# A change to a kernel

A Trainium2 kernel in raw Bass. Each change is traced through the code before it is run; then its result is given, and at the end why.

## The inputs

From the reference program:

~~~python
D_MODEL = 2048
BATCH = 1
SEQ = 256
DEPTH = 1
DEC_BATCH = 8
DEC_SEQ = 4
PAST_LEN = 256
PAGE_SIZE = 128
A_WIDTH = D_MODEL
A_GROUPS = 8
A_GROUP_DIM = A_WIDTH // A_GROUPS
CHUNK = 128
N_HEADS = 16
KV_HEADS = 4
HEAD_DIM = 128
Q_PER_KV = N_HEADS // KV_HEADS
ROPE_DIM = HEAD_DIM // 4
ROPE_THETA = 500000.0
CMP_BLOCK = 32
SLC_BLOCK = 64
CMP_PER_SLC = SLC_BLOCK // CMP_BLOCK
N_SELECT = 8
WINDOW = 512
Q_BLOCK = 128
SCALE = HEAD_DIM ** -0.5
N_GROUPS = 4
EXPERTS_PER_GROUP = 8
N_EXPERTS = N_GROUPS * EXPERTS_PER_GROUP
TOP_K_IN_GROUP = 2
EXPERT_DIM = 256
EPS = 1e-6
NEG = -1e30
FORCE_BONUS = 1e4
Q_COLS = N_HEADS * HEAD_DIM
KV_COLS = KV_HEADS * HEAD_DIM
IN_COLS = 2 * A_WIDTH + Q_COLS + 6 * KV_COLS + 3 * N_HEADS + 2 * D_MODEL
kernel_name = 'hybrid_gmlp_nsa_hmoe_step'
~~~

The reference program's inputs, by name, type and shape:

~~~text
x_prompt: float32 [1, 256, 2048]
x_sample: float32 [8, 4, 2048]
cache_k_cmp: float32 [1, 20, 128, 4, 128]
cache_v_cmp: float32 [1, 20, 128, 4, 128]
cache_k_slc: float32 [1, 20, 128, 4, 128]
cache_v_slc: float32 [1, 20, 128, 4, 128]
state_k_win: float32 [1, 8, 256, 4, 128]
state_v_win: float32 [1, 8, 256, 4, 128]
page_table: int32 [8, 2]
g_mix: float32 [1, 2048]
w_in: float32 [1, 2048, 13360]
a_ln_g: float32 [1, 2048]
a_ln_b: float32 [1, 2048]
a_w_s: float32 [1, 8, 128, 128]
a_b_s: float32 [1, 8, 128]
cmp_pe_k: float32 [1, 32, 128]
cmp_w1_k: float32 [1, 32, 128, 128]
cmp_w2_k: float32 [1, 128, 128]
cmp_pe_v: float32 [1, 32, 128]
cmp_w1_v: float32 [1, 32, 128, 128]
cmp_w2_v: float32 [1, 128, 128]
w_pa: float32 [1, 2048, 2048]
w_pb: float32 [1, 2048, 2048]
w_o: float32 [1, 2048, 2048]
g_ffn: float32 [1, 2048]
w_rg: float32 [1, 2048, 4]
b_rg: float32 [1, 4]
w_re: float32 [1, 2048, 32]
b_re: float32 [1, 32]
w_gate: float32 [1, 32, 2048, 256]
w_up: float32 [1, 32, 2048, 256]
w_down: float32 [1, 32, 256, 2048]
g_final: float32 [2048]
~~~

## The kernel

This version passes the check below. Parts that the changes do not touch are left out, as marked.

~~~python
from contextlib import ExitStack
import numpy as np
import concourse.bass as bass
from concourse import mybir
F32 = mybir.dt.float32
F32R = mybir.dt.float32r
I32 = mybir.dt.int32
U32 = mybir.dt.uint32
ALU = mybir.AluOpType
ACT = mybir.ActivationFunctionType
AX_X = mybir.AxisListType.X
ds = bass.ds
P = 128
D = 2048
KT = D // P
SEQ, DB, DT = 256, 8, 4
NS = DB * DT
TOK = SEQ + NS
ROWS = (P, P, NS)
# ... lines 20 to 31 left out
NE = NG * EPG
ED = 256
CAP = 64
MAXCH = -(-TOK // CAP)
NOVF = 2 * TOK // CAP
NITEM = NE + NOVF
# ... lines 38 to 98 left out
def bcast(ap, shape):
    return ap.broadcast_to(shape)
# ... lines 101 to 105 left out
    def link(self, ins):
        ins.then_inc(self.sem, 1)
        self.n += 1
        self.eng.wait_ge(self.sem, self.value())
def apart(eng, sem, value, passed):
    if not (isinstance(value, int) and value <= 0):
        eng.wait_ge(sem, value)
        eng.sem_inc(passed, 1)
# ... lines 114 to 117 left out
        per = chain.n - start
# ... lines 119 to 135 left out
def build(nc, a, outs, cap_debug=None):
    (y_prompt, y_sample, o_kcp, o_vcp, o_ksp, o_vsp, o_kwp, o_vwp,
     o_kcs, o_vcs, o_kss, o_vss, o_kws, o_vws, o_vchunk) = outs
    with ExitStack() as ctx:
        def sb(name, shape, dt=F32):
            return ctx.enter_context(nc.sbuf_tensor(name, shape, dt))
# ... lines 142 to 145 left out
        ypair_d = nc.dram_tensor("ypair_d", (2 * TOK, D), F32, kind="Internal").ap()
# ... lines 147 to 150 left out
        END = W0 + 4 * 8 * 256 + 1024
        base = -(-nc.sbuf_base // 32) * 32
        mem = sb("mem", [P, END])
        def rounded(name, shape, col):
            return nc.alloc_sbuf_tensor_at(name, shape, F32R, offset=base + 4 * col)
        hT = mem[:, H0:Q0].rearrange("p (k t) -> p k t", k=KT)
        qT = mem[:, Q0:Q0 + KT * TOK].rearrange("p (k t) -> p k t", k=KT)
        v_tok = mem[:, U0:U0 + 3 * D].rearrange("p (t c) -> p t c", t=3)
        uT = mem[:, U0 + 3 * D:K0].rearrange("p (k t) -> p k t", k=KT)
        kv = mem[:, K0:W0].rearrange("p (t c) -> p t c", t=3)
        ring = mem[:, W0:W0 + 4 * 8 * 256].rearrange("p (s k c) -> p s k c", s=4, k=8)
        rowsT = mem[:, U0:U0 + 18 * 512].rearrange("p (j n) -> p j n", j=CB)
        w1 = mem[:, Q0:Q0 + CB * P].rearrange("p (j e) -> p j e", j=CB)
        kx = mem[:, U0:U0 + 2 * 2048].rearrange("p (b t c) -> p b t c", b=2, t=4)
        vx = mem[:, U0 + 4096:U0 + 8192].rearrange("p (b t c) -> p b t c", b=2, t=4)
        kxT = mem[:, U0 + 8192:U0 + 8192 + 2048].rearrange("p (h c) -> p h c", h=KVH)
        mT = mem[:, K0:K0 + KT * TOK].rearrange("p (k t) -> p k t", k=KT)
        ln_g = mem[:, K0:K0 + D]
        ln_b = mem[:, K0 + D:K0 + 2 * D]
        ws_raw = mem[:, K0 + 4096:K0 + 5120].rearrange("p (g j) -> p g j", g=AG)
        wsT = mem[:, K0 + 5120:K0 + 6144].rearrange("p (g j) -> p g j", g=AG)
        sbias = mem[:, K0 + 6144:K0 + 6144 + AG * TOK].rearrange("p (g t) -> p g t", g=AG)
        wss_raw = mem[0:NS, K0 + 8448:K0 + 8704].rearrange("p (g j) -> p g j", g=AG)
        wssT = mem[0:NS, K0 + 8704:K0 + 8960].rearrange("p (g j) -> p g j", g=AG)
        PIECE = 4 * 2 * ED
        staging = [mem[:, Q0 + PIECE * q:Q0 + PIECE * (q + 1)] for q in range(6)]
        X0 = Q0 + 6 * PIECE
        xg = mem[0:CAP, X0:X0 + D]
        g_ffn = mem[:, X0:X0 + D]
        SP0 = K0
        split = [rounded(f"split{n}", [P, 2, PIECE], SP0 + 2 * PIECE * n) for n in range(4)]
        y_sb = mem[:, SP0 + 8 * PIECE:SP0 + 8 * PIECE + D // 2]
        halves = mem[:, SP0 + 8 * PIECE + D // 2:SP0 + 8 * PIECE + D // 2 + 2 * ED]
        S0 = SP0 + 8 * PIECE
# ... lines 185 to 194 stand in the diff
        HALF_K = KT // 2
        XT0 = END
        h_lo = rounded("h_lo", [P, KT, TOK], H0)
        h_hi = rounded("h_hi", [P, KT, TOK], XT0)
        u_lo = rounded("u_lo", [P, KT, TOK], U0 + 3 * D)
# ... lines 200 to 208 left out
        out_hi = [[(0, rounded(f"out_hi{u}", [P, 8, 256], at))] for u, at in
                  enumerate((K0 + KT * TOK, K0 + KT * TOK + 2048, Q0 + 4 * PIECE, Q0 + 5 * PIECE))]
# ... lines 211 to 255 left out
        hn_at = [[mem[:, o + D * t:o + D * (t + 1)] for t in range(3)] for o in (U0, W0)]
# ... lines 257 to 274 left out
        rs = sb("rs", [P, 12, 3])
# ... lines 276 to 279 left out
        posn = sb("posn", [P, 3, NE])
        posn2 = kT[:].rearrange("p b h t -> p (b h t)")[:, 1440:1536].rearrange("p (t e) -> p t e", t=3)
        slotf = sb("slotf", [P, 3, 2])
        ss_o = sb("ss_o", [P, 3, 2 * 4])
        in_item = sb("in_item", [P, 6])
# ... lines 285 to 290 stand in the diff
        def c_(name, rows=P):
            o, w = CONSTS[name]
            return cst[0:rows, o:o + w]
        ident = c_("ident")
        ps = ctx.enter_context(nc.psum_tensor("ps", [P, 8, 512], F32))
        def score_parts(b):
            for c, (w, at, wide) in enumerate(((0, 0, P), (1, 0, P), (0, 1, 2 * P), (1, 1, 2 * P), (0, 0, NCB), (1, 0, NCB))):
# ... lines 298 to 304 left out
        S = {}
        for n in ("x_in consts_in small_in_in w_aux_in w1_in cols_turned ln_in ws_in ptab_in "
                  "page_in0 page_in1 page_in2 page_in3 kx_in0 kx_in1 vx_in0 vx_in1 gate_out gate_in h2_out yp_in0 yp_in1 yp_in2 "
# ... lines 308 to 310 left out
                  "squares rstd_sq normed tp_full tp_free tp_act "
# ... lines 312 to 314 left out
                  "q_staged v_staged s_full sc_ready p_exp p_ready pt_full pt_act pt_dve pv_done o_ev "
                  "kx_ev_act kx_ev_dve vcs_full o_rows oT_full qp_ready t_full tsc_ready tp_exp tp_ready tpt_full tpt_act tpt_dve tpv_done to_ev "
                  "pool_init v_ev v_ready u_ev sp_full sp_done "
                  "ws_masked w_hi w_lo x_hi x_lo m_ev_act m_ev_dve wo_ev zsq lg_full lg_done rank_full rank_done "
# ... lines 319 to 325 stand in the diff
        block = ctx.enter_context(nc.Block())
        N_STORES_KV = 6 + 4 + 2 * DB
        N_STORES_A = N_STORES_KV + 1
        KV_IT, Q_IT, V_IT, U_IT, M_IT, O_IT = 6, 4, 4, 4, 8, 4
# ... lines 330 to 348 left out
        def load_x(eng):
            for t in range(2):
                eng.dma_start(xt[:, t, :], a["x_prompt"][0, t * P:(t + 1) * P, :]).then_inc(s.x_in, 16)
            eng.dma_start(xt[0:NS, 2, :], a["x_sample"].rearrange("b t d -> (b t) d")).then_inc(s.x_in, 16)
# ... lines 353 to 359 left out
        def _(sp):
            load_x(sp)
            def load(it, u, src, col):
# ... lines 363 to 365 left out
                sp.dma_start(ring[:, u], src[:, 8 * h:8 * h + 8, ds(col, 256)]).then_inc(w_sems[u], 16)
# ... lines 367 to 390 left out
            def load_piece(e, q, done):
                if q < 4:
                    for c, view in enumerate((wg, wu)):
                        sp.dma_start(staging[q][:, c * 4 * ED:(c + 1) * 4 * ED],
                                     view[:, ds(e, 1), 4 * q:4 * q + 4].rearrange("p a k f -> p (a k f)")).then_inc(done, 16)
                else:
                    sp.dma_start(staging[q], wd[:, ds(e, 1), q - 4].rearrange("p a f -> p (a f)")).then_inc(done, 16)
            sp.wait_ge(s.m_ev_dve, 2 * M_IT)
            sp.wait_ge(s.stores_a, 16 * N_STORES_A)
            sp.dma_start(g_ffn, a["g_ffn"][0].partition_broadcast(P)).then_inc(s.gain_in, 16)
            for q in range(4):
                load_piece(0, q, piece_sems[q])
            sp.wait_ge(s.w_used, 4 * IT_END)
            for q in range(4, 6):
                load_piece(0, q, piece_sems[q])
            def experts(j):
                for b in range(2):
                    e = j * 2 + b
                    for q in range(6):
# ... lines 410 to 412 left out
                        if isinstance(e, int) and e == 0:
                            apart(sp, s.lo_done, q + 1, s.sp_passed)
                        else:
                            apart(sp, s.lo_done, before(e - 1, q) + 1, s.sp_passed)
                        load_piece(e + (1 if q < 4 else 0), q, piece_sems[q])
            loop(sp, None, NE // 2, experts, last=True)
            sp.wait_ge(s.ids_ready, 1)
            n_ovf = sp.value_load(ovf_e[0:1, NOVF:NOVF + 1], min_val=0, max_val=NOVF)
            with sp.If(n_ovf > 0):
                with sp.Fori(0, n_ovf) as o:
                    apart(sp, s.o_free, o + 1, s.sp_passed)
# ... lines 424 to 437 stand in the diff
                sp.dma_start(dst, fin[t][0:ROWS[t]]).then_inc(s.stores_s, 16)
            sp.wait_ge(s.stores_s, 48)
            sp.wait_ge(s.stores_a, 16 * N_STORES_A)
            sp.wait_ge(s.stores_g, 32)
        @block.gpsimd
        def _(pool):
# ... lines 444 to 447 left out
            pool.dma_start(rb[:, 0:NG], a["b_rg"][0].partition_broadcast(P)).then_inc(s.ptab_in, 16)
            pool.dma_start(rb[:, NG:], a["b_re"][0].partition_broadcast(P)).then_inc(s.ptab_in, 16)
            pool.wait_ge(s.normed, 3)
            for n, cache in enumerate(("cache_k_cmp", "cache_v_cmp")):
                rows = a[cache].rearrange("l n t h d -> t (l n) (h d)")
                def pages(i, n=n, rows=rows):
                    for b in range(PB):
# ... lines 455 to 458 left out
                        page = pool.value_load(ptab[0:1, ds(i * PB + b, 1)], min_val=0, max_val=a[cache].shape[1] - 1)
                        pool.dma_start(page_rows[:, b], rows[:, ds(page, 1)].rearrange("p a c -> p (a c)")).then_inc(page_sems[b], 16)
# ... lines 461 to 472 left out
            def keys_in(i, b):
                pages = pages_of(i, b)
                apart(pool, s.kxT_full, i * 8 + 4 * (b - 1), s.pool_passed)
                for u in range(2):
                    pool.dma_start(kx[:, b, u], ks[:, ds(pages[u], 1)].rearrange("p a c -> p (a c)")).then_inc(kx_sems[b], 16)
                pool.dma_start(kx[:, b, 2:4], kw[:, ds(i * 2 + b, 1)].rearrange("p a u c -> p (a u) c")).then_inc(kx_sems[b], 16)
            def values_in(i, b):
                pages = pages_of(i, b)
                apart(pool, s.tpv_done, i * 2 + (b - 1), s.pool_passed)
                for u in range(2):
                    pool.dma_start(vx[:, b, u], vs[:, ds(pages[u], 1)].rearrange("p a c -> p (a c)")).then_inc(vx_sems[b], 16)
                pool.dma_start(vx[:, b, 2:4], vw[:, ds(i * 2 + b, 1)].rearrange("p a u c -> p (a u) c")).then_inc(vx_sems[b], 16)
# ... lines 485 to 494 left out
            nc.gpsimd.memset(wss_raw, 0.0).then_inc(s.pool_init, 1)
            pool.dma_start(ws_raw, a["a_w_s"][0].rearrange("g i j -> i g j")).then_inc(s.ws_in, 16)
            pool.wait_ge(s.pool_init, 1)
# ... lines 498 to 500 left out
            for t in range(2):
                pool.dma_start(sbias[:, :, t * P:(t + 1) * P], a["a_b_s"][0].partition_broadcast(P)).then_inc(s.ln_in, 16)
            for b in range(DB):
                pool.dma_start(sbias[:, :, SEQ + DT * b:SEQ + DT * b + DT], a["a_b_s"][0, :, 0:DT].partition_broadcast(P)).then_inc(s.ln_in, 16)
            pool.dma_start(ln_g, a["a_ln_g"][0].partition_broadcast(P)).then_inc(s.ln_in, 16)
            pool.dma_start(ln_b, a["a_ln_b"][0].partition_broadcast(P)).then_inc(s.ln_in, 16)
# ... lines 507 to 511 left out
            pool.wait_ge(s.normed, 6)
            nc.gpsimd.memset(xg, 0.0).then_inc(s.pool_init, 1)
            pool.wait_ge(s.ids_ready, 1)
            pool.wait_ge(s.h2_out, 48)
            pool.wait_ge(s.pool_init, 2)
            def fetch(item, copied, n, arrived):
                nc.gpsimd.tensor_copy(idx_in[:], slots[0:CAP, ds(item, 1), 0:1].rearrange("p a k -> p (a k)")).then_inc(copied, 1)
# ... lines 519 to 522 left out
            def scatter(item, copied, n, done):
                nc.gpsimd.tensor_copy(idx_out[:], slots[:, ds(item, 1), 1:2].rearrange("p a k -> p (a k)")).then_inc(copied, 1)
                apart(pool, copied, n, s.pool_passed)
                pool.indirect_dma_start(out=ypair_d.rearrange("n (h c) -> (n h) c", h=2), out_offset=bass.IndirectOffsetOnAxis(ap=idx_out[:, 0:1], axis=0),
                                        in_=y_sb, in_offset=None,
                                        bounds_check=4 * TOK - 1, oob_is_err=False).then_inc(done, 16)
            fetch(0, s.idx_ready, 1, s.xg_in)
            nc.gpsimd.tensor_scalar(slots[:, :, 1], slots[:, :, 1], c_("half"), None, ALU.add).then_inc(s.pool_init, 1)
            pool.wait_ge(s.pool_init, 3)
            pool.wait_ge(s.xg_in, 16)
            pool.wait_ge(s.xt_done, 1)
            fetch(1, s.idx_ready, 2, s.xg_in)
            def items(j):
                for b in range(2):
                    e = j * 2 + b
                    if not (isinstance(e, int) and e >= NE - 2):
                        apart(pool, s.xg_in, (e + 2) * 16, s.pool_passed)
                        apart(pool, s.xt_done, e + 2, s.pool_passed)
# ... lines 541 to 543 left out
            def y_rows_out(e):
                apart(pool, s.y_out, e * 16, s.pool_passed)
                apart(pool, s.y_act, e + 1, s.pool_passed)
# ... lines 547 to 549 left out
            pool.wait_ge(s.y_out, 16 * NE)
            n_ovf = pool.value_load(ovf_e[0:1, NOVF:NOVF + 1], min_val=0, max_val=NOVF)
            with pool.If(n_ovf > 0):
                with pool.Fori(0, n_ovf) as o:
                    fetch(o + NE, s.o_idx, o * 2 + 1, s.o_xg)
                    apart(pool, s.o_ya, o + 1, s.pool_passed)
# ... lines 556 to 561 stand in the diff
            act.dma_start(cst[:], a["consts"]).then_inc(s.consts_in, 16)
            act.dma_start(small_in[0:KT, 0], a["g_mix"][0].rearrange("(k p) -> k p", p=P)).then_inc(s.small_in_in, 16)
            act.dma_start(small_in[:, 1], a["cmp_pe_k"][0]).then_inc(s.small_in_in, 16)
            act.dma_start(small_in[:, 2], a["cmp_pe_v"][0]).then_inc(s.small_in_in, 16)
            act.dma_start(w2[:, 0], a["cmp_w2_k"][0]).then_inc(s.w_aux_in, 16)
            act.dma_start(w2[:, 1], a["cmp_w2_v"][0]).then_inc(s.w_aux_in, 16)
            def sum_squares(which, t, wait_sem, value):
                if wait_sem is not None:
                    act.wait_ge(wait_sem, value)
                after(act, s.squares, 3 * which + t + (SQ_O if which == 2 else 0))
                A(squares_at[which][0:ROWS[t]], xt[0:ROWS[t], t, :], ACT.Square, accum_out=ss[0:ROWS[t], t:t + 1]).then_inc(s.squares, 1)
            act.wait_ge(s.x_in, 48)
            act.wait_ge(s.dve_init, 1)
            for t in range(3):
                sum_squares(0, t, None, 0)
            act.wait_ge(s.squares, 3)
            A(rstd[:], ss[:], ACT.Sqrt, bias=epsb[:, 0:1], scale=1.0 / D).then_inc(s.rstd_sq, 1)
            act.wait_ge(s.normed, 3)
            act.dma_start(wbr, w_view[:, :, C_BR:C_BR + 48]).then_inc(s.small_in_in, 16)
            def round_slot(slots, u, arrived):
                act.wait_ge(w_sems[u], arrived)
                for k0, hi in slots[u]:
                    ins = nc.scalar.copy(hi[:], ring[:, u, k0:k0 + hi.shape[1]])
                ins.then_inc(s.w_hi, 1)
            for t in range(3):
                act.wait_ge(s.tp_free, 3 + 4 * (t + 1))
                rows = slice(t * P, t * P + ROWS[t])
                nc.scalar.copy(hkv_hi[:, :, rows], hT[:, :, rows]).then_inc(s.x_hi, 1)
            for u in range(4):
                round_slot(ring_hi, u, 16)
            def kv_even(i):
# ... lines 593 to 597 left out
                nc.scalar.copy(kv_cols_at[0], ps[:, 0:2, 0:TOK]).then_inc(s.kv_ev_act, 1)
# ... lines 599 to 603 left out
                nc.scalar.copy(kv[0:NS, 2, ds(i * 512, 256)], part).then_inc(s.kv_ev_act, 1)
# ... lines 605 to 610 left out
            act.wait_ge(s.dve_init, 2)
            for t in range(3):
                r = ROWS[t]
                for c, src in enumerate((1, 2, 0)):
                    A(gbr[0:r, t, :, c], ps[0:r, 0, t * 48:(t + 1) * 48].rearrange("p (h c) -> p h c", c=3)[:, :, src], ACT.Sigmoid).then_inc(s.br_done, 1)
# ... lines 616 to 630 left out
            for n in range(2):
# ... lines 632 to 637 left out
                A(dst[:, :, 1], src[:, :, 1], ACT.Gelu_apprx_tanh).then_inc(s.cmp_hid, 1)
            def x_rounded(hi, src, half):
                k = slice(HALF_K * half, HALF_K * (half + 1))
                nc.scalar.copy(hi[:, k], src[:, k]).then_inc(s.x_hi, 1)
# ... lines 642 to 647 left out
            def q_even(i):
# ... lines 649 to 653 left out
                nc.scalar.copy(qT[:, ds(i * 4, 2), :], ps[:, 0:2, 0:TOK]).then_inc(s.q_ev_act, 1)
# ... lines 655 to 664 left out
            def heads(kh, last):
                for g in range(GQ):
# ... lines 667 to 671 left out
                    nc.scalar.copy(pT[:, 0:4 * P], ps[:, 4]).then_inc(s.pt_act, 1)
            exps(0, 0)
            kv_heads(act, None, heads)
            def keys_left(n):
                for h in (2, 3):
                    act.wait_ge(s.kxT_full, n * 4 + (h + 1))
                    nc.scalar.copy(kxT[:, h], ps[:, 5 + h % 3]).then_inc(s.kx_ev_act, 1)
# ... lines 679 to 688 left out
            def sample(i):
                for b in range(2):
# ... lines 691 to 694 left out
                    nc.scalar.copy(tpT, ps[:, 2]).then_inc(s.tpt_act, 1)
# ... lines 696 to 707 left out
            def v_act(i):
                for b in range(2):
                    round_ahead(i + IT_V, b, 0)
                    act.wait_ge(s.w_used, chunk_done(i + IT_V, b))
                    A(cols_at[b][:], ps[:, 3 * b:3 * b + 2, 0:TOK], ACT.Gelu_apprx_tanh).then_inc(s.v_ev, 1)
# ... lines 713 to 715 left out
            A(rstd[:], mv[:, :, 1], ACT.Sqrt, bias=epsb[:, 0:1]).then_inc(s.rstd_sq, 1)
            def u_act(i):
                for b in range(2):
# ... lines 719 to 722 left out
                    A(uT[:, ds(i * 4 + 2 * b, 2), :], ps[:, 3 * b:3 * b + 2, 0:TOK], ACT.Gelu_apprx_tanh).then_inc(s.u_ev, 1)
# ... lines 724 to 739 left out
            def gates(first):
                def body(j):
                    for b in range(2):
# ... lines 743 to 748 left out
                        A(sig[:, b], ps[:, 0:2, 0:TOK], ACT.Sigmoid).then_inc(s.m_ev_act, 1)
# ... lines 750 to 762 left out
            def w_o_rounded(i):
                for b in range(2):
                    w_rounded(i + 2 * M_IT + 1, 2 * b, True)
                    act.wait_ge(s.w_used, chunk_done(i + IT_O, b))
                    nc.scalar.copy(cols_at[b][:], ps[:, 3 * b:3 * b + 2, 0:TOK]).then_inc(s.v_ev, 1)
# ... lines 768 to 770 left out
            def chunk_squares(n, arrived, done):
                act.wait_ge(s.wo_ev, arrived)
                for t in range(3):
                    r = ROWS[t]
                    act.wait_ge(s.squares, done + t)
                    A(kcT[0:r, 0:256], xt[0:r, t, ds(n * 256, 256)], ACT.Square, accum_out=ss_o[0:r, t, ds(n, 1)]).then_inc(s.squares, 1)
# ... lines 777 to 779 left out
            act.wait_ge(s.dve_init, 3)
            A(rstd[:], ss[:], ACT.Sqrt, bias=epsb[:, 0:1], scale=1.0 / D).then_inc(s.rstd_sq, 1)
            def round_weights(slot, q, arrived, n, done):
                act.wait_ge(arrived, n)
                nc.scalar.copy(split[slot][:, 0], staging[q]).then_inc(done, 1)
# ... lines 785 to 787 left out
            for t in range(3):
                r = ROWS[t]
                for k4 in range(4):
                    n = 4 * t + k4
                    if n in h2_by_act:
                        act.wait_ge(s.tp_full, T_FFN + n + 1)
                        nc.scalar.copy(hT[:, 4 * k4:4 * k4 + 4, t * P:t * P + r],
# ... lines 795 to 797 left out
            for t in range(3):
                A(g8[:, t, 0:NG], lg[:, t, 0:NG], ACT.Exp, bias=rs[:, 0, t:t + 1], accum_out=rs[:, 1, t:t + 1]).then_inc(s.lg_done, 1)
            act.wait_ge(s.zsq, 2)
            A(rs[:, 3], rs[:, 2], ACT.Exp).then_inc(s.lg_done, 1)
# ... lines 802 to 809 left out
            def rows_hi(b, full, n, done):
                act.wait_ge(full, n)
                nc.scalar.copy(xgT[b][:, :, 0], ps[:, 0:2].rearrange("p n (k c) -> p (n k) c", c=CAP)).then_inc(done, 1)
            def hidT_hi(bank, full, n, done):
                act.wait_ge(full, n)
                nc.scalar.copy(hidT[:, 0, :, CAP:2 * CAP], ps[:, bank, 0:2 * CAP].rearrange("p (f c) -> p f c", f=2)).then_inc(done, 1)
# ... lines 816 to 822 stand in the diff
            act.wait_ge(s.h2_out, 48)
            act.wait_ge(s.lg_full, 3)
            round_weights(2, 2, piece_sems[2], 32, s.hi_done)
            round_weights(3, 3, piece_sems[3], 32, s.hi_done)
            rows_hi(0, s.xt_done, 1, s.xgh_done)
            piece_hi(0, 0, 0)
            piece_hi(0, 0, 1)
            rows_hi(1, s.xt_done, 2, s.xgh_done)
            def item(j):
                for b in range(2):
# ... lines 833 to 840 left out
                    A(hgate, ps[0:CAP, 2 + b, 0:ED], ACT.Silu).then_inc(s.hg_done, 1)
# ... lines 842 to 849 left out
                    if not (isinstance(e, int) and e >= NE - 2):
                        rows_hi(b, s.xt_done, e + 3, s.xgh_done)
# ... lines 852 to 854 left out
            with act.If(n_ovf > 0):
                with act.Fori(0, n_ovf) as o:
# ... lines 857 to 859 left out
                            act.wait_ge(s.o_used, o * 6 + (q - 3))
                        round_weights(q % 4, q, s.o_w, (o + 1) * 160, s.o_hi)
                    halves_left(2, s.o_used, o * 6 + 4, s.fold_in)
                    act.wait_ge(s.fold_done, o + (NE + 1))
# ... lines 864 to 873 stand in the diff
        def _(dve):
            ch = Chain(dve, s.dve_chain)
            V = nc.vector
            link = ch.link
            V.memset(epsb[:], EPS)
            V.memset(ss[:], 1.0).then_inc(s.dve_init, 1)
            V.memset(ss_o[:], 1.0)
            V.memset(gsm[:], 0.0)
            V.memset(gbr[:], 0.0).then_inc(s.dve_init, 1)
# ... lines 883 to 887 left out
            def evac(out, in_, gain=None):
# ... lines 889 to 893 left out
                else:
                    V.tensor_tensor(out, src, gain, ALU.mult).then_inc(s.tp_free, 1)
# ... lines 896 to 899 left out
            def norm(which, sq_value):
# ... lines 901 to 903 left out
                for t in range(3):
                    r = ROWS[t]
                    V.tensor_scalar(hn[t][0:r], xt[0:r, t, :], rstd[0:r, t:t + 1], None, ALU.mult).then_inc(s.normed, 1)
# ... lines 907 to 943 left out
            def kv_rows(i):
# ... lines 945 to 947 left out
                V.tensor_copy(kv[0:NS, 2, ds(i * 512 + 256, 256)], part).then_inc(s.kv_ev_dve, 1)
# ... lines 949 to 967 left out
            dve.sem_inc(s.roped, 1)
            dve.wait_ge(s.br_done, 9)
            link(V.tensor_tensor(gbr[:, :, :, 2], gbr[:, :, :, 2], bcast(c_("anyvalid").unsqueeze(2), [P, 3, NH]), ALU.mult))
            dve.sem_inc(s.gates_done, 1)
# ... lines 972 to 976 left out
            dve.sem_inc(s.kT_ready, 1)
            for n in range(2):
# ... lines 979 to 981 left out
                def pages(i, n=n, pe_b=pe_b):
                    for b in range(PB):
                        dve.wait_ge(s.page_T, n * PAGES + (i * PB + (b + 1)))
                        V.tensor_tensor(rowsT[:, :, ds(i * (PB * 16) + b * 16, 16)],
                                        ps[:, 6 + b % 2].rearrange("p (a j) -> p j a", j=CB), pe_b, ALU.add).then_inc(s.page_ev, 1)
                loop(dve, ch, PAGES // PB, pages)
                for t in range(2):
                    dve.wait_ge(s.tp_full, tp[0] + 1)
                    V.tensor_tensor(rowsT[:, :, (16 + t) * 16:(17 + t) * 16],
                                    ps[:, 6 + tp[0] % 2].rearrange("p (a j) -> p j a", j=CB), pe_b, ALU.add).then_inc(s.tp_free, 1)
# ... lines 992 to 1009 left out
            def rope_q(i, b):
# ... lines 1011 to 1014 left out
                V.tensor_tensor(turned, turned, sinb, ALU.mult).then_inc(s.rot_done, 1)
                dve.wait_ge(s.rot_done, i * 4 + (2 * b + 1))
                V.tensor_tensor(q2, q2, turned, ALU.add).then_inc(s.rot_done, 1)
            def q_odd(i):
# ... lines 1019 to 1027 left out
                V.tensor_copy(qT[:, ds(i * 4 + 2, 2), :], ps[:, 3:5, 0:TOK]).then_inc(s.q_ev_dve, 1)
# ... lines 1029 to 1034 left out
            dve.sem_inc(s.q_ready, 1)
# ... lines 1036 to 1040 left out
            def maxima(n, b):
# ... lines 1042 to 1047 left out
                V.tensor_scalar(st[:, 6:12], st[:, 0:6], -SCALE, None, ALU.mult).then_inc(s.sc_ready, 1)
# ... lines 1049 to 1059 left out
            def leave(n, b):
                apart(dve, s.pv_done, n + 1, s.dve_passed)
                V.tensor_copy(qT[:, ds(n, 1), 0:SEQ].rearrange("p a t -> p (a t)"), ps[:, 6 + b, 0:SEQ]).then_inc(s.o_ev, 1)
            def stage_q(kh):
                V.tensor_copy(q_st, qT[:, ds(kh * GQ, GQ), 0:SEQ]).then_inc(s.q_staged, 1)
# ... lines 1065 to 1099 left out
            def keys_left(n):
                for h in (0, 1):
                    dve.wait_ge(s.kxT_full, n * 4 + (h + 1))
                    V.tensor_copy(kxT[:, h], ps[:, 5 + h % 3]).then_inc(s.kx_ev_dve, 1)
            def sample_maxima(n, b):
# ... lines 1105 to 1108 left out
                V.tensor_scalar(st[:, 3:6], st[:, 0:3], -SCALE, None, ALU.mult).then_inc(s.tsc_ready, 1)
            def sample_weigh(n, b):
# ... lines 1111 to 1116 left out
                V.tensor_scalar(tpr[:, b, 576:608], tpr[:, b, 576:608], st[:, 2:3], None, ALU.mult).then_inc(s.tp_ready, 1)
# ... lines 1118 to 1120 left out
            def out_left(n):
                dve.wait_ge(s.oT_full, n + 1)
                own = ps[:, 4, P:2 * P].rearrange("p (h c) -> p h c", h=KVH)[:, :, 0:16].rearrange("p h (g t) -> p h g t", g=GQ)
                V.tensor_copy(qT[:, :, ds(n * DT + SEQ, DT)].rearrange("p (h g) t -> p h g t", h=KVH), own).then_inc(s.to_ev, 1)
# ... lines 1125 to 1149 left out
            def v_rows(i, b):
# ... lines 1151 to 1153 left out
                V.tensor_copy(v_tok[0:NS, 2, ds(i * 512 + b * 256, 256)], part).then_inc(s.kv_ev_dve, 1)
# ... lines 1155 to 1176 left out
            dve.sem_inc(s.rstd_sq, 1)
# ... lines 1178 to 1192 left out
            dve.sem_inc(s.v_ready, 1)
            dve.wait_ge(s.u_ev, 2 * U_IT)
            for k in range(KT):
# ... lines 1196 to 1198 left out
                V.tensor_tensor(uT[:, k, :], uT[:, k, :], t_, ALU.mult).then_inc(s.sp_done, 1)
# ... lines 1200 to 1208 left out
            def merge(first):
                def body(j):
                    for b in range(2):
# ... lines 1212 to 1222 left out
                        dve.sem_inc(s.m_ev_dve, 1)
# ... lines 1224 to 1242 left out
            def o_rows_in(i, b):
# ... lines 1244 to 1248 left out
                V.tensor_tensor(x1_, x1_, part, ALU.add).then_inc(s.wo_ev, 1)
# ... lines 1250 to 1254 left out
            V.tensor_reduce(ss[:], ss_o[:], AX_X, ALU.add).then_inc(s.dve_init, 1)
            dve.wait_ge(s.gain_in, 16)
            dve.wait_ge(s.rstd_sq, 4)
            link(V.reciprocal(rstd[:], rstd[:]))
            for t in range(3):
                r = ROWS[t]
                V.scalar_tensor_tensor(out=hn_at[1][t][0:r].rearrange("p (k q) -> p k q", k=KT), in0=xt[0:r, t, :].rearrange("p (q k) -> p k q", k=KT),
                                       scalar=rstd[0:r, t:t + 1], in1=g_ffn[0:r].rearrange("p (q k) -> p k q", k=KT),
                                       op0=ALU.mult, op1=ALU.mult).then_inc(s.normed, 1)
# ... lines 1264 to 1272 left out
            def rest_of_weights(slot, q, hi, n, done):
                dve.wait_ge(hi, n)
                V.tensor_tensor(split[slot][:, 1], staging[q], split[slot][:, 0].bitcast(F32), ALU.subtract).then_inc(done, 1)
# ... lines 1276 to 1290 left out
            dve.sem_inc(s.zsq, 1)
# ... lines 1292 to 1305 left out
            dve.sem_inc(s.zsq, 1)
# ... lines 1307 to 1310 left out
            V.tensor_tensor(selm[:], oh[:, :, 0], oh[:, :, 1], ALU.add).then_inc(s.rank_done, 1)
# ... lines 1312 to 1323 left out
            for sh in (1, 2, 4, 8, 16):
                nxt = 3 - cur
                V.tensor_copy(novf[:, nxt, 0:sh], novf[:, cur, 0:sh])
                link(V.tensor_tensor(novf[:, nxt, sh:], novf[:, cur, sh:], novf[:, cur, 0:NE - sh], ALU.add))
# ... lines 1328 to 1331 left out
            link(V.tensor_tensor(ovf_cmp, bcast(incl.unsqueeze(1), [P, NOVF, NE]),
                                 c_("ovf_no").rearrange("p (o e) -> p o e", o=NOVF), ALU.is_le))
            link(V.tensor_reduce(ovf_ef[:, 0:NOVF], ovf_cmp, AX_X, ALU.add))
# ... lines 1335 to 1337 left out
            for t in range(3):
                ins = V.tensor_copy(posn[0:ROWS[t], t], ps[0:ROWS[t], 1, t * NE:(t + 1) * NE])
            link(ins)
            link(V.scalar_tensor_tensor(out=excl, in0=excl, scalar=float(CAP), in1=c_("base")[:, 0:NE], op0=ALU.mult, op1=ALU.subtract))
            link(V.tensor_scalar(excl, excl, float((NE - 1) * CAP), None, ALU.add))
            link(V.tensor_scalar(posn2[:], posn[:], float(CAP), None, ALU.is_ge))
            link(V.tensor_tensor(posn2[:], posn2[:], bcast(excl.unsqueeze(1), [P, 3, NE]), ALU.mult))
            link(V.tensor_tensor(posn[:], posn[:], bcast(c_("base")[:, 0:NE].unsqueeze(1), [P, 3, NE]), ALU.add))
            link(V.tensor_tensor(posn[:], posn[:], posn2[:], ALU.add))
            for k in range(2):
                link(V.tensor_tensor(posn2[:], posn[:], oh[:, :, k], ALU.mult))
                link(V.tensor_reduce(slotf[:, :, k], posn2[:], AX_X, ALU.add))
            link(V.tensor_tensor(item_off, bcast(slotf[:].rearrange("p t k -> p (t k)").unsqueeze(2), [P, 6, NITEM]),
                                 bcast(c_("base").unsqueeze(1), [P, 6, NITEM]), ALU.subtract))
            link(V.tensor_scalar(item_hot, item_off, float(CAP), None, ALU.is_lt))
# ... lines 1353 to 1363 stand in the diff
            link(V.scalar_tensor_tensor(out=slots[:].rearrange("p i c -> p c i"), in0=held, scalar=-1.0, in1=empty, op0=ALU.add, op1=ALU.add))
            dve.sem_inc(s.ids_ready, 1)
            def piece_lo(e, b, q):
                if q > 5:
# ... lines 1368 to 1370 left out
                rest_of_weights((6 * b + q) % 4, q, s.hi_done, before(e, q) + 1, s.lo_done)
# ... lines 1372 to 1380 left out
            for q in range(2, 4):
                rest_of_weights(q, q, s.hi_done, q + 1, s.lo_done)
# ... lines 1383 to 1386 left out
            def item(j):
                for b in range(2):
# ... lines 1389 to 1393 left out
                    V.tensor_tensor(hid, hgate, ps[0:CAP, 2 + b, ED:2 * ED], ALU.mult).then_inc(s.hid_done, 1)
# ... lines 1395 to 1403 left out
            with dve.If(n_ovf > 0):
                with dve.Fori(0, n_ovf) as o:
                    rows_lo(0, s.o_xgh, o + 1, s.o_xgT)
                    for q in range(6):
                        rest_of_weights(q % 4, q, s.o_hi, o * 6 + (q + 1), s.o_lo)
# ... lines 1409 to 1436 stand in the diff
            T = nc.tensor.transpose
            tp = [0]
            def group(parts):
                n = tp[0]
# ... lines 1441 to 1452 left out
            def norm_T(which, then=None):
                hn, base = hn_at[which], 3 * which
                for t in range(3):
                    pe.wait_ge(s.normed, base + t + 1)
                    for k4 in range(4):
                        group([(q * P, hn[t][0:ROWS[t], (4 * k4 + q) * P:(4 * k4 + q + 1) * P]) for q in range(4)])
# ... lines 1459 to 1512 left out
            for n in range(2):
# ... lines 1514 to 1533 left out
                if n == 0:
                    M(ps[:, 2, 0:288], w2[:, 0], hidcT[:, 0], start=True, stop=True).then_inc(s.kc_full, 1)
# ... lines 1536 to 1614 left out
            def keys_T(n, b, heads):
                for h in heads:
# ... lines 1617 to 1620 left out
                    ins.then_inc(s.kxT_full, 1)
# ... lines 1622 to 1720 left out
            for k in range(KT):
# ... lines 1722 to 1725 left out
                M(ps[:, k % 2, SEQ:TOK], v_tok[0:NS, 2, k * P:(k + 1) * P], wssT[:, g, :], start=True, stop=True).then_inc(s.sp_full, 1)
# ... lines 1727 to 1763 left out
            assert tp[0] == T_FFN
            for t in range(3):
                r = ROWS[t]
                pe.wait_ge(s.normed, 3 + t + 1)
# ... lines 1768 to 1781 left out
            for t in range(3):
                r = ROWS[t]
                for j in range(t):
                    M(ps[0:r, 1, t * NE:(t + 1) * NE], c_("ones")[:, 0:r], selm[:, j], start=(j == 0), stop=False)
                M(ps[0:r, 1, t * NE:(t + 1) * NE], c_("before", r)[:, 0:r], selm[0:r, t], start=(t == 0), stop=True)
            for t in range(3):
                r = ROWS[t]
                ins = M(ps[:, 1, 96:128], c_("ones", r), selm[0:r, t], start=(t == 0), stop=(t == 2))
            ins.then_inc(s.rank_full, 1)
            pe.wait_ge(s.rank_done, 2)
# ... lines 1792 to 1798 stand in the diff
            def rows_T(done):
                for k in range(KT):
                    ins = T(ps[:, k // 8, (k % 8) * CAP:(k % 8 + 1) * CAP], xg[:, k * P:(k + 1) * P], ident[0:CAP, 0:CAP])
                ins.then_inc(done, 1)
            def gate_up(x, bank, slot0, lo, n, done, pieces=range(4)):
                out = ps[:, bank].rearrange("p (c f) -> p c f", c=2)
                for q in pieces:
                    pe.wait_ge(lo, n + (q + 1))
                    w = split[(slot0 + q) % 4].rearrange("p h (c k f) -> p h k c f", c=2, k=4)
                    for k in range(4):
                        M(out, x[:, 4 * q + k].rearrange("p h c -> p (h c)"), w[:, 0, k], start=(q == 0 and k == 0), stop=False)
                        ins = M(out, x[:, 4 * q + k].rearrange("p h c -> p (h c)"), w[:, 1, k], start=False, stop=(q == 3 and k == 3))
                    ins.then_inc(done, 1)
            def fold(bank, ready, n, done):
                pe.wait_ge(ready, n)
                M(ps[0:CAP, bank], c_("fold"), halves, start=True, stop=True).then_inc(done, 1)
# ... lines 1815 to 1818 left out
            def down(y_bank, slot0, lo, n, done):
                for f in range(2):
                    pe.wait_ge(lo, n + (f + 1))
                    sl = split[(slot0 + f) % 4]
                    for c4 in range(4):
# ... lines 1824 to 1826 left out
                        M(out, hidT[:, 0, f, at], sl[:, 0, c], start=(f == 0 and c4 < 2), stop=False)
# ... lines 1828 to 1857 left out
            with pe.If(n_ovf > 0):
                pe.wait_ge(s.y_act, NE)
                pe.wait_ge(s.lo_done, 6 * NE)
                pe.sem_inc(s.o_free, 1)
                with pe.Fori(0, n_ovf) as o:
# ... lines 1863 to 1871 left out
                    pe.wait_ge(s.o_ya, o + 1)
                    pe.sem_inc(s.o_free, 1)
# ... lines 1874 to 1893 left out
~~~

## The check

Each version is built for the chip and then run in the instruction-level simulator with its race detector on. The run must end, and the outputs must be finite and agree with the reference within bounds. A version can fail by a data race, a semaphore race, a deadlock, NaN or inf, wrong values, a read of memory that it has not written, or a refusal by the build. The simulator fills memory that was never written with NaN and refuses most reads of bytes that still belong to an earlier tile. The race detector takes semaphore waits and drains, with what follows from them, as order. Queue order serves between TensorE's matmuls and transposes, except in the row-tile case below; on another engine it does not order a compute instruction's write after an earlier compute instruction's read, whatever the distance. It also counts as data races, when nothing orders them, two engines on one PSUM bank and 32-partition quadrant, reads included; two matmuls from different row tiles of one tiling mode into one bank and quadrant; and two Pool instructions in which different Q7 cores both read or both write the same 16 partitions, the cores being counted from each operand's start partition. A wait on an engine's compute instruction covers its earlier compute instructions. Most reads of SBUF or PSUM bytes last written under another tensor's name are refused, padding included.

## Change 1, to the kernel above

~~~diff
--- before.py
+++ after.py
@@ -185,10 +185,9 @@
         row_hot = mem[:, S0:S0 + 6 * CAP].rearrange("p (n c) -> p n c", n=6)
         item_off = mem[:, S0 + 6 * CAP:S0 + 6 * (CAP + NITEM)].rearrange("p (n i) -> p n i", n=6)
         item_hot = mem[:, S0 + 6 * (CAP + NITEM):S0 + 6 * (CAP + 2 * NITEM)].rearrange("p (n i) -> p n i", n=6)
-        item_val = mem[:, S0 + 6 * (CAP + 2 * NITEM):S0 + 6 * (CAP + 4 * NITEM)].rearrange("p (n c i) -> p n c i", n=6, c=2)
-        assert X0 + D <= SP0 and SP0 + 8 * PIECE + D <= END
+        item_val = mem[:, S0 + 6 * (CAP + 2 * NITEM):S0 + 6 * (CAP + 5 * NITEM)].rearrange("p (n c i) -> p n c i", n=6, c=3)
+        assert X0 + D <= SP0 and S0 + 6 * (CAP + 5 * NITEM) <= END
         xgT = [rounded(f"xgT{b}", [P, KT, 2, CAP], H0 + 2 * KT * CAP * b) for b in range(2)]
-        yp = [mem[:, D * b:D * (b + 1)] for b in range(6)]
         gfin = mem[:, 6 * D:7 * D]
         fin = [mem[:, (7 + b) * D:(8 + b) * D] for b in range(3)]
         xt = sb("xt", [P, 3, D])
@@ -285,6 +284,7 @@
         ovf_cmp = kT[:].rearrange("p b h t -> p (b h t)")[:, 0:NOVF * NE].rearrange("p (o e) -> p o e", o=NOVF)
         ovf_ef = sb("ovf_ef", [P, NOVF + 1])
         ovf_e = sb("ovf_e", [P, NOVF + 1], I32)
+        slot_w = sb("slot_w", [P, NITEM])
         slots = sb("slots", [P, NITEM, 2], I32)
         idx_in = sb("idx_in", [CAP, 1], I32)
         idx_out = sb("idx_out", [P, 1], I32)
@@ -319,7 +319,7 @@
                   "ids_ready xg_in xt_done xgh_done xgT_ready hg_done hid_done ht_done hidTh_done hidT_ready "
                   "y_act y_out piece_in0 piece_in1 piece_in2 piece_in3 piece_in4 piece_in5 hi_done lo_done piece_used "
                   "fold_in fold_done idx_ready out_idx_ready gain_in o_idx o_xg o_w o_xt o_xgh o_xgT o_hg o_hid o_ht o_hidTh o_hidT o_hi o_lo o_used o_ya o_free o_yout "
-                  "x2_done fin_ready dve_init kxT_full").split():
+                  "fin_ready dve_init kxT_full").split():
             S[n] = sem(n)
         s = type("Sems", (), S)
         w_view = a["w_in"].rearrange("l (k p) c -> p (l k) c", p=P)
@@ -424,14 +424,8 @@
                     e = sp.value_load(ovf_e[0:1, ds(o, 1)], min_val=0, max_val=NE - 1)
                     for q in range(6):
                         load_piece(e, q, s.o_w)
-            yp_sems = [s.yp_in0, s.yp_in1, s.yp_in2]
             sp.wait_ge(s.pool_init, 4)
-            for t in range(3):
-                for k in range(2):
-                    r = ROWS[t]
-                    sp.dma_start(yp[2 * t + k][0:r], ypair_d[k * TOK + t * P:k * TOK + t * P + r, :]).then_inc(yp_sems[t], 16)
-                if t == 0:
-                    sp.dma_start(gfin, a["g_final"].partition_broadcast(P)).then_inc(s.gain_in, 16)
+            sp.dma_start(gfin, a["g_final"].partition_broadcast(P)).then_inc(s.gain_in, 16)
             for t in range(3):
                 sp.wait_ge(s.fin_ready, t + 1)
                 dst = y_prompt[0, t * P:(t + 1) * P, :] if t < 2 else y_sample.rearrange("b t d -> (b t) d")
@@ -556,6 +550,14 @@
                     scatter(o + NE, s.o_idx, o * 2 + 2, s.o_yout)
                     apart(pool, s.o_yout, (o + 1) * 16, s.pool_passed)
             pool.sem_inc(s.pool_init, 1)
+            pool.wait_ge(s.normed, 6)
+            summed = [s.yp_in0, s.yp_in1, s.yp_in2]
+            for k in range(2):
+                for t in range(3):
+                    r = ROWS[t]
+                    if k:
+                        pool.wait_ge(summed[t], 16)
+                    pool.dma_start(xt[0:r, t, :], ypair_d[k * TOK + t * P:k * TOK + t * P + r, :], accum_op=ALU.add).then_inc(summed[t], 16)
         @block.scalar
         def _(act):
             A = nc.scalar.activation
@@ -816,7 +818,7 @@
             def y_leaves(e, b):
                 act.wait_ge(s.piece_used, before(e, 5) + 1)
                 after(act, s.y_out, e * 16)
-                nc.scalar.copy(y_sb.rearrange("p (n c) -> p n c", n=2), ps[:, 4 + 2 * b:6 + 2 * b]).then_inc(s.y_act, 1)
+                A(y_sb.rearrange("p (n c) -> p n c", n=2), ps[:, 4 + 2 * b:6 + 2 * b], ACT.Copy, scale=slot_w[:, ds(e, 1)]).then_inc(s.y_act, 1)
             def halves_left(bank, full, n, done):
                 act.wait_ge(full, n)
                 nc.scalar.copy(halves, ps[:, bank]).then_inc(done, 1)
@@ -864,10 +866,9 @@
                     A(hgate, ps[0:CAP, 2, 0:ED], ACT.Silu).then_inc(s.o_hg, 1)
                     hidT_hi(2, s.o_ht, o + 1, s.o_hidTh)
                     act.wait_ge(s.o_used, o * 6 + 6)
-                    nc.scalar.copy(y_sb.rearrange("p (n c) -> p n c", n=2), ps[:, 4:6]).then_inc(s.o_ya, 1)
-            for t in range(3):
-                act.wait_ge(s.x2_done, t + 1)
-                sum_squares(2, t, None, 0)
+                    A(y_sb.rearrange("p (n c) -> p n c", n=2), ps[:, 4:6], ACT.Copy, scale=slot_w[:, ds(o + NE, 1)]).then_inc(s.o_ya, 1)
+            for t, summed in enumerate((s.yp_in0, s.yp_in1, s.yp_in2)):
+                sum_squares(2, t, summed, 32)
                 act.wait_ge(s.squares, 6 + SQ_O + t + 1)
                 A(rstd[:, t:t + 1], ss[:, t:t + 1], ACT.Sqrt, bias=epsb[:, 0:1], scale=1.0 / D).then_inc(s.rstd_sq, 1)
         @block.vector
@@ -1353,11 +1354,14 @@
             link(V.scalar_tensor_tensor(out=item_hot, in0=item_off, scalar=0.0, in1=item_hot, op0=ALU.is_ge, op1=ALU.mult))
             V.tensor_tensor(item_val[:, :, 0], item_hot, bcast(c_("token").unsqueeze(2), [P, 6, NITEM]), ALU.mult)
             V.tensor_tensor(item_val[:, :, 1], item_hot, bcast(c_("pair").unsqueeze(2), [P, 6, NITEM]), ALU.mult)
+            for k in range(2):
+                V.tensor_tensor(item_val[:, k::2, 2], item_hot[:, k::2], bcast(rs[:, 8 + k].unsqueeze(2), [P, 3, NITEM]), ALU.mult)
             link(V.tensor_tensor(item_off, item_off, item_hot, ALU.mult))
             link(V.tensor_reduce(in_item[:], item_off, AX_X, ALU.add))
             V.tensor_tensor(row_hot, bcast(c_("iota64").unsqueeze(1), [P, 6, CAP]), bcast(in_item[:].unsqueeze(2), [P, 6, CAP]),
                             ALU.is_equal).then_inc(s.rank_done, 1)
             dve.wait_ge(s.rank_full, 2)
+            V.tensor_copy(slot_w[:], ps[:, 4, 2 * NITEM:3 * NITEM])
             held = ps[:, 4, 0:2 * NITEM].rearrange("p (c i) -> p c i", c=2)
             empty = item_off.rearrange("p n i -> p (n i)")[:, 0:2 * NITEM].rearrange("p (c i) -> p c i", c=2)
             link(V.tensor_scalar(empty, held, 0.5, float(NOWHERE), ALU.is_lt, ALU.mult))
@@ -1409,28 +1413,14 @@
                     dve.wait_ge(s.o_hg, o + 1)
                     V.tensor_tensor(hid, hgate, ps[0:CAP, 2, ED:2 * ED], ALU.mult).then_inc(s.o_hid, 1)
                     hidT_lo(2, s.o_hidTh, o + 1, s.o_hidT)
-            yp_sems = [s.yp_in0, s.yp_in1, s.yp_in2]
-            def combine(t):
-                r = ROWS[t]
-                xr = xt[0:r, t, :]
-                dve.wait_ge(yp_sems[t], 32)
-                for k in range(2):
-                    ins = V.scalar_tensor_tensor(out=xr, in0=yp[2 * t + k][0:r], scalar=rs[0:r, 8 + k, t:t + 1], in1=xr, op0=ALU.mult, op1=ALU.add)
-                    if k == 0:
-                        link(ins)
-                ins.then_inc(s.x2_done, 1)
             def finish(t):
                 r = ROWS[t]
                 dve.wait_ge(s.rstd_sq, 4 + t + 1)
                 link(V.reciprocal(rstd[:, t:t + 1], rstd[:, t:t + 1]))
                 V.scalar_tensor_tensor(out=fin[t][0:r], in0=xt[0:r, t, :], scalar=rstd[0:r, t:t + 1], in1=gfin[0:r], op0=ALU.mult, op1=ALU.mult).then_inc(s.fin_ready, 1)
-            combine(0)
-            combine(1)
             dve.wait_ge(s.gain_in, 32)
-            finish(0)
-            combine(2)
-            finish(1)
-            finish(2)
+            for t in range(3):
+                finish(t)
         @block.tensor
         def _(pe):
             M = nc.tensor.matmul
@@ -1792,7 +1782,7 @@
             for h in range(2):
                 for n in range(6):
                     r = ROWS[n // 2]
-                    ins = M(ps[h * CAP:(h + 1) * CAP, 4, 0:2 * NITEM], row_hot[0:r, n], item_val[0:r, n].rearrange("p c i -> p (c i)"),
+                    ins = M(ps[h * CAP:(h + 1) * CAP, 4, 0:3 * NITEM], row_hot[0:r, n], item_val[0:r, n].rearrange("p c i -> p (c i)"),
                             start=(n == 0), stop=(n == 5))
             ins.then_inc(s.rank_full, 1)
             pe.wait_ge(s.ids_ready, 1)
~~~

### Trace

1. The diff, in order.
 - `item_val` goes from c=2 to c=3, and the space assert is rewritten. `yp` goes.
 - New tensor `slot_w` [128, NITEM] F32. Semaphore `x2_done` goes.
 - SP loses the six `yp` loads and keeps the `gfin` load after `pool_init` 4.
 - Pool gains six accumulating DMAs from `ypair_d` into `xt`, on `yp_in0..2`.
 - ACT: `y_leaves` and the overflow copy become ACTIVATE Copy with `scale=slot_w[...]`. The final squares wait on `yp_in` at 32.
 - DVE: two multiplies fill plane 2 of `item_val`, one copy fills `slot_w`, and `combine` goes.
 - PE: the slot matmul in bank 4 widens to 3*NITEM.

2. Sizes. TOK = 288, NOVF = 576/64 = 9, NITEM = 41. `item_val` starts at S0 + 6*(64+82) = S0+876 and takes 6*3*41 = 738 columns, ending at S0+1614. The former assert allowed S0+2048 <= END with D = 2048, so 1614 fits. `kv` needs 3*3072 columns, so W0 = K0+9216 and END = K0+18432, while S0 = K0+16384: S0+2048 is exactly END. `item_hot` ends where `item_val` begins, so the two do not overlap.

3. Does the longer `item_val` meet `halves` (S0+1024 to S0+1536) or `y_sb`? Both already shared columns with the old form, `halves` up to S0+1368. `y_sb` and `halves` are written by ACT from PE results, and PE has `pe.wait_ge(s.ids_ready, 1)` after the slot matmul. `ids_ready` comes after DVE has waited for `rank_full` 2, the end of the PE reads. The added columns up to 1614 have no printed other user at that time.

4. Plane 2. The pair index is n = 2t+k, because `slotf` is flattened "(t k)". `item_val[:, k::2, 2]` gives n = k, k+2, k+4, which is [P,3,41]. `item_hot[:, k::2]` matches, and `rs[:, 8 + k].unsqueeze(2)` is [P,3,1] broadcast. k=0 takes n=0,2,4 with t=0,1,2, and k=1 takes n=1,3,5. The weight is the one the old `combine` used, `rs[0:r, 8 + k, t:t + 1]`.

5. Is `rs[:, 8]` written by then? The writing lines are left out. The printed Exp of `rs[:, 2]` into `rs[:, 3]` follows `zsq` 2, which precedes the rank work, and there is left-out room between that and this point. That cannot be settled here and stays a small risk. Partitions 32..127 of t=2 are read too, but the neighbours `rs[:, 0, t:t+1]` and `lg[:, t, 0:NG]` are handled on all partitions, and the matmul takes rows 0:r only.

6. Ordering of plane 2. `item_hot` was linked just before. PE waits on `rank_done`, raised by the `row_hot` instruction, which comes after the two new multiplies on the same engine, so that wait covers them. `item_hot` is read only, also by the next `item_off` multiply. These instructions are closed.

7. Matmul. The moving operand is 123 fp32 columns, the output 492 bytes per partition, inside the 2 KiB bank. For h=0 the output is partitions 0..63 and for h=1 partitions 64..127. By the Trainium skill's PSUM page the start flag clears a bank by quadrant, so h=1 leaves the sums of h=0 alone. Each group runs n=0..5 to its end before the next starts. The h=0 and h=1 results are identical, matching `y_sb`, whose 128 partitions are 64 slots times two column halves.

8. `V.tensor_copy(slot_w[:], ps[:, 4, 82:123])` follows the wait for `rank_full` 2 and reads one PSUM operand. All 128x41 elements are written. The linked instructions after it wait on a later DVE completion, and only then comes `ids_ready`. PE waits for `ids_ready`, and ACT reads `slot_w` after `piece_used` from PE, so write before read holds. PE's next use of bank 4 also follows `ids_ready`.

9. ACT operands. `slot_w[:, ds(e, 1)]` is [128,1] fp32 in SBUF; a register offset on a [P,1] operand already occurs in `ss_o[..., ds(n, 1)]`. The ScalarE page of the Trainium skill allows a per-partition pointer scale, with copy in every table set. e runs 0..31 and overflow o+32 runs 32..40, within 41 columns. An empty slot has weight 0 and its scatter index stays out of bounds. A filled slot holds exactly one hot row, so the weight is its own.

10. Accumulating DMA. It is issued from Pool, where the Trainium skill's DMA page puts accumulate. Source and destination are both fp32, each row 2048 elements, and SBUF partitions are dim 0. The same page warns that nothing holds the destination bytes between read and write. For k=1 the code has `pool.wait_ge(summed[t], 16)`: first DMA t raises 0 to 16 and is the only one before that wait, the second raises it to 32. For t=0, 1 and 2 the semaphores are separate, so no other increments can fill the count.

11. Source ordering. Before them stand `pool.wait_ge(s.y_out, 16 * NE)` and, per overflow trip, the wait for `o_yout` (o+1)*16. Every scatter into `ypair_d` has therefore landed. k=0 reads rows 0..287 and k=1 rows 288..575, with t=2 taking 32 rows.

12. Destination ordering. The last readers of `xt` are the FFN norm on DVE, counted 4..6 in `normed`, and Pool waits for 6. Earlier ACT chunk squares precede DVE's `ss` reduction and `rstd_sq` 4, hence `normed`. The last write was DVE's `V.tensor_tensor(x1_, x1_, part, ALU.add)` under `xt`, so the accumulate reads written bytes of that name.

13. The removed `x2_done` also ordered ACT after DVE. Could the ACT scratch, `ss` or `rstd` now race? `yp_in` 32 follows `y_out`, which follows `y_act` 32, PE, and the DVE `lo_done` and hidden rows that PE consumed; `normed` 6 covers the old `rstd` reads. The left-out address of `squares_at[2]` lies behind the same chain for item work. ACT writes `rstd` column t+1 while DVE inverts column t, different bytes.

14. The end. ACT waits 32 on `yp_in0`, `yp_in1`, `yp_in2` in turn, and `rstd_sq` reaches 5, 6, 7 for `finish`. `gain_in` reaches 32 without DVE's `finish`, since SP's `gfin` load needs only `pool_init` 4, incremented before Pool's new waits. There is no cycle. DVE reads `xt` after ACT, which waited for the DMA, so that order carries over.

15. Forecast. Nothing certain fails. The remaining risks are the left-out position of the `rs[:, 8]` writes and the builder's view of the stepped slice and the Copy scale. The riskiest new access is the second accumulate into `xt`, closed by `pool.wait_ge(summed[t], 16)`, with `pool.wait_ge(s.normed, 6)` closing the first. A pass is expected.

Verdict before the run: it passes the check (chance of passing: 82 in 100).

### Result

The version passed the check. It also gave the right result on a Trainium2 chip.

## Why change 1 passed

A near version failed with a data race:

~~~text
RaceCondition: Single-core race (core 0)
WRITE(mem) without proper synchronization with prior op WRITE(mem) that updates piece_in4 to 512, but this WRITE only waited on piece_in4 >= 496. Both are SDMA packets (numbered per (queue, engine) ring, over the whole run, in the order their producers registered them): prior is packets on HWDGE queue of SP (qSPDynamicHW) engines 0,1,2,3,4,5,6,7,8,9,10,11,12,13,14,15 (#474 on engine 0); current is packets on HWDGE queue of SP (qSPDynamicHW) engines 0,1,2,3,4,5,6,7,8,9,10,11,12,13,14,15 (#476 on engine 0): same ring (engine 0), but no packet from #474 up to (not including) #476 carries DMB or W [cut]
[cut]
~~~

From that version to this one:

~~~diff
--- before.py
+++ after.py
@@ -425,6 +425,5 @@
                     for q in range(6):
                         load_piece(e, q, s.o_w)
-            sp.wait_ge(s.xt_done, NE)
-            sp.wait_ge(s.lo_done, 6 * NE - 2)
+            sp.wait_ge(s.pool_init, 4)
             sp.dma_start(gfin, a["g_final"].partition_broadcast(P)).then_inc(s.gain_in, 16)
             for t in range(3):
@@ -551,4 +550,5 @@
                     scatter(o + NE, s.o_idx, o * 2 + 2, s.o_yout)
                     apart(pool, s.o_yout, (o + 1) * 16, s.pool_passed)
+            pool.sem_inc(s.pool_init, 1)
             pool.wait_ge(s.normed, 6)
             summed = [s.yp_in0, s.yp_in1, s.yp_in2]
~~~

The repair leaves the `gfin` load in its place and puts `sp.wait_ge(s.pool_init, 4)` before it instead of the waits on `xt_done` and `lo_done`. `gfin` is `mem[:, 6 * D:7 * D]`, a region that the expert pieces also use. The message shows the overlap: two SP DMA writes to `mem`, the prior one being the load that brings `piece_in4` to 512 = 32 * 16, the last expert's q=4 piece.

In the near version SP waited for `lo_done` at 6 * NE - 2 = 190. In piece order that count covers only the last expert's q=0..3, as 6 * 31 + 4 = 190. Nothing then said that its q=4 piece had landed, and the Trainium skill's DMA page says that one queue does not order two DMAs.

Here `pool.sem_inc(s.pool_init, 1)` stands behind `pool.wait_ge(s.y_out, 16 * NE)`. `y_out` needs the last `y_act`, which `y_leaves` gives only after `act.wait_ge(s.piece_used, before(e, 5) + 1)`. The matmuls behind that count wait in `down` on `lo_done`, whose subtraction reads `staging[q]` after `hi_done` and the piece's arrival. On overflow, `o_yout` closes each trip's loads likewise.

The rule comes from the DMA page and the message: a DMA write over bytes that an earlier SP DMA writes needs a wait that implies that the earlier one is complete. The accumulates have such a wait too, `pool.wait_ge(summed[t], 16)`.

The trace in hindsight. The forecast was right. Steps 10 to 12 decided it: they close both accumulates into `xt` and their `ypair_d` source. The trace is incomplete at `gfin`: step 14 uses `pool_init` 4 only to exclude a cycle and never asks whether the load overwrites `staging[4]`, the place where the near version failed. The result settles step 15's doubts on the stepped slice and the Copy scale, and on this run the `rs[:, 8]` writes of step 5. Steps 5 and 13 rested on left-out lines, for the `rs[:, 8]` writers and for `squares_at[2]`.

To carry over. When a load into reused SBUF is moved or its wait changed, name the last DMA into each overlapped region and check that the new wait implies that DMA's full completion count; a progress count two short of the end does not.
